# A change to a kernel

A Trainium2 kernel in Tile. Each change is traced through the code before it is run; then its result is given, and at the end why.

## The reference

~~~python
import jax, jax.numpy as jnp
from jax import lax
import numpy as np
D_MODEL = 1024
BATCH = 1
SEQ = 2048
DEPTH = 1
CHUNK = 64
EXPAND = 2
E_A = EXPAND * D_MODEL // 2
E_B = EXPAND * D_MODEL // 2
A_GROUPS = 8
A_BLOCK = 128
B_GROUPS = 8
CONV_WIDTH = 31
PLE_DIM = 256
NORM_EPS = 1e-6
LN_EPS = 1e-5
N_IN = 3 * E_A + 3 * E_B + 2 * D_MODEL
SPLIT_IDX = [E_A, 2 * E_A, 3 * E_A, 3 * E_A + E_B, 3 * E_A + 2 * E_B,
             3 * E_A + 3 * E_B, 3 * E_A + 3 * E_B + D_MODEL]
kernel_name = "hybrid_gmlp_conformer_gated_trunk"
def _rmsnorm(x, g):
    xf = x.astype(jnp.float32)
    y = xf * lax.rsqrt(jnp.mean(xf * xf, axis=-1, keepdims=True) + NORM_EPS)
    return (y * g.astype(jnp.float32)).astype(x.dtype)
def _normalize(x):
    xf = x.astype(jnp.float32)
    mu = jnp.mean(xf, axis=-1, keepdims=True)
    var = jnp.mean(jnp.square(xf - mu), axis=-1, keepdims=True)
    return (xf - mu) * lax.rsqrt(var + LN_EPS)
def _chunk_causal_mask():
    c = jnp.arange(A_BLOCK) // CHUNK
    return c[:, None] >= c[None, :]
def _spatial_gating_branch(u, v, z, ln_g, ln_b, ws, bs):
    b_, s_, _ = v.shape
    v = (_normalize(v) * ln_g.astype(jnp.float32) + ln_b.astype(jnp.float32)).astype(u.dtype)
    ws = jnp.where(_chunk_causal_mask()[None], ws, jnp.zeros_like(ws))
    vb = v.reshape(b_, s_ // A_BLOCK, A_BLOCK, A_GROUPS, E_A // A_GROUPS)
    mixed = jnp.einsum('gij,bnjgc->bnigc', ws, vb) + bs.T[:, :, None]
    mixed = mixed.reshape(b_, s_, E_A)
    return u * mixed * jax.nn.silu(z)
def _conformer_conv_branch(a, a_gate, z, conv_w, conv_b, gn_g, gn_b):
    h = a * jax.nn.sigmoid(a_gate)
    h = lax.conv_general_dilated(
        h, conv_w[:, None, :].astype(h.dtype), window_strides=(1,),
        padding=[(CONV_WIDTH - 1, 0)], dimension_numbers=('NWC', 'WIO', 'NWC'),
        feature_group_count=E_B) + conv_b
    b_, s_, _ = h.shape
    hn = _normalize(h.reshape(b_, s_, B_GROUPS, E_B // B_GROUPS)).reshape(b_, s_, E_B)
    hn = (hn * gn_g.astype(jnp.float32) + gn_b.astype(jnp.float32)).astype(a.dtype)
    return jax.nn.silu(hn) * jax.nn.silu(z)
def setup_inputs(seed: int = 0) -> dict:
    key = jax.random.key(seed)
    ks = jax.random.split(key, 20)
    f32 = jnp.float32
    nrm = lambda k, shape, scale: jax.random.normal(k, shape, f32) * scale
    return {
        "x": nrm(ks[0], (BATCH, SEQ, D_MODEL), 1.0),
        "p": nrm(ks[1], (DEPTH, BATCH, SEQ, PLE_DIM), 1.0),
        "norm_g": 1.0 + nrm(ks[2], (DEPTH, D_MODEL), 0.05),
        "w_in": nrm(ks[3], (DEPTH, D_MODEL, N_IN), D_MODEL ** -0.5),
        "b_in": nrm(ks[4], (DEPTH, N_IN), 0.02),
        "a_ln_g": 1.0 + nrm(ks[5], (DEPTH, E_A), 0.05),
        "a_ln_b": nrm(ks[6], (DEPTH, E_A), 0.02),
        "a_ws": nrm(ks[7], (DEPTH, A_GROUPS, A_BLOCK, A_BLOCK), A_BLOCK ** -0.5),
        "a_bs": 1.0 + nrm(ks[8], (DEPTH, A_GROUPS, A_BLOCK), 0.1),
        "b_conv_w": nrm(ks[9], (DEPTH, CONV_WIDTH, E_B), CONV_WIDTH ** -0.5),
        "b_conv_b": nrm(ks[10], (DEPTH, E_B), 0.02),
        "b_gn_g": 1.0 + nrm(ks[11], (DEPTH, E_B), 0.05),
        "b_gn_b": nrm(ks[12], (DEPTH, E_B), 0.02),
        "w_pa": nrm(ks[13], (DEPTH, E_A, D_MODEL), E_A ** -0.5),
        "w_pb": nrm(ks[14], (DEPTH, E_B, D_MODEL), E_B ** -0.5),
        "w_out": nrm(ks[15], (DEPTH, D_MODEL, D_MODEL), D_MODEL ** -0.5),
        "ple_norm_g": 1.0 + nrm(ks[16], (DEPTH, D_MODEL), 0.05),
        "w_ple_gate": nrm(ks[17], (DEPTH, D_MODEL, D_MODEL), D_MODEL ** -0.5),
        "w_ple": nrm(ks[18], (DEPTH, PLE_DIM, D_MODEL), PLE_DIM ** -0.5),
        "final_g": 1.0 + nrm(ks[19], (D_MODEL,), 0.05),
    }
def reference(x, p, norm_g, w_in, b_in, a_ln_g, a_ln_b, a_ws, a_bs, b_conv_w, b_conv_b,
              b_gn_g, b_gn_b, w_pa, w_pb, w_out, ple_norm_g, w_ple_gate, w_ple, final_g):
    for i in range(DEPTH):
        h = _rmsnorm(x, norm_g[i])
        proj = jnp.einsum('bsd,dn->bsn', h, w_in[i]) + b_in[i]
        u, v, za, ab, ab_gate, zb, g_a, g_b = jnp.split(proj, SPLIT_IDX, axis=-1)
        y_a = _spatial_gating_branch(jax.nn.gelu(u), jax.nn.gelu(v), za,
                                     a_ln_g[i], a_ln_b[i], a_ws[i], a_bs[i])
        y_b = _conformer_conv_branch(ab, ab_gate, zb, b_conv_w[i], b_conv_b[i],
                                     b_gn_g[i], b_gn_b[i])
        merged = (jax.nn.sigmoid(g_a) * jnp.einsum('bse,ed->bsd', y_a, w_pa[i])
                  + jax.nn.sigmoid(g_b) * jnp.einsum('bse,ed->bsd', y_b, w_pb[i]))
        x = x + jnp.einsum('bsd,de->bse', merged, w_out[i])
        ple_gate = jax.nn.sigmoid(jnp.einsum('bsd,de->bse', _rmsnorm(x, ple_norm_g[i]), w_ple_gate[i]))
        x = x + ple_gate * jnp.einsum('bsk,kd->bsd', p[i], w_ple[i])
    return _rmsnorm(x, final_g)
_drawn_inputs = setup_inputs
def setup_inputs(seed=0):
    import zlib
    import numpy as np
    out = dict(_drawn_inputs(seed))
    spreads = {}
    factors = {'b_in': 5.833,
     'a_ln_g': 6.916,
     'a_ln_b': 31.952,
     'a_bs': 3.316,
     'b_conv_b': 8.0,
     'b_gn_g': 5.645,
     'b_gn_b': 26.707,
     'ple_norm_g': 25.757}
    for name, (base, spread) in spreads.items():
        noise = np.random.default_rng([zlib.crc32(name.encode()), seed]).standard_normal(out[name].shape)
        drawn = base * np.exp(spread * noise) if base else spread * noise
        out[name] = __import__('jax').numpy.asarray(drawn.astype(out[name].dtype))
    for name, factor in factors.items():
        out[name] = (out[name] * factor).astype(out[name].dtype)
    return out
~~~

## The kernel

This version passes the check below. Parts that the changes do not touch are left out, as marked.

~~~python
from contextlib import ExitStack
import concourse.bass as bass
import concourse.tile as tile
from concourse import mybir
from concourse._compat import with_exitstack
F32 = mybir.dt.float32
F32R = mybir.dt.float32r
AF = mybir.ActivationFunctionType
ALU = mybir.AluOpType
PSUM = bass.MemoryType.PSUM
P = 128
S = 2048
D = 1024
KT = D // P
TAPS = 31
HALO = TAPS - 1
PLE_K = 2
T = 512
NB = S // T
NT = T // P
RMS_EPS = 1e-6
LN_EPS = 1e-5
LATENCY, SAME = 130.0, {"dve": 60.0, "act": 60.0}
TABLE, DMA_NS, DMA_RATE = 1283.0, 2000.0, 360.0
WINDOW, GRACE, SWITCH = 300, 50.0, 100
W = 2 * T
NS = S // W
# ... lines 28 to 33 stand in the diff
ALL = slice(0, T)
class Plan:
    def __init__(self, tc):
        self.tc = tc
        self.ops = []
        self.seen = {}
        self.rings = {}
        self.far = set()
        self.lag = 0
        self.rank = []
    def add(self, engine, ns, ins, out, *ins_, also=(), table=None):
        me, wait, tiles = len(self.ops), set(), set()
        aps = [(a, False) for a in ins_ if hasattr(a, "offset")] + [(a, True) for a in (out, *also)]
        for a, writes in aps:
            if a.space not in (bass.MemoryType.SB, PSUM) and a.name not in self.far:
                continue
            row = a.ap[0][0]
            first = a.offset % row
            last = first + sum(step * (n - 1) for step, n in a.ap[1:])
            past = self.seen.get(a.name)
            if past is None:
                past = self.seen[a.name] = []
                t = a.tensor
                self.rings.setdefault(t.tag, (t.tag_meta.bufs, []))[1].append(a.name)
            tiles.add(a.name)
            whole = a.space == PSUM
            over = [op for f, l, op, w in past if (w or writes) and (whole or (f <= last and first <= l))]
            wait.update(over)
            if writes:
                past[:] = [p for p in past if not (first <= p[0] and p[1] <= last)]
            past.append((first, last, me, writes))
        wait.discard(me)
        self.ops.append((engine, ns, ins, wait, tiles, table))
        self.rank.append(me + self.lag)
    def fix_order(self):
        ops, seq = self.ops, self.schedule()
        last = {}
        for i in seq:
            engine, many = ops[i][0], ops[i][2]
            for ins in many if isinstance(many, list) else [many]:
# ... lines 74 to 76 left out
                if engine != "dma":
                    last[engine] = ins.ins.name
    def schedule(self):
# ... lines 80 to 82 left out
        users = [[] for _ in range(n)]
# ... lines 84 to 104 left out
        def slot(i):
            at = 0.0
            for t in ops[i][4]:
# ... lines 108 to 114 left out
                if k >= bufs:
                    if len(freed[tag]) <= k - bufs:
                        return None
                    at = max(at, sorted(freed[tag])[k - bufs])
            return at
        while len(order) < n:
# ... lines 121 to 123 left out
            for e, c in cand.items():
                picks = []
                for i in c:
                    if rank[i] > rank[by_rank[oldest]] + WINDOW:
                        continue
                    at = slot(i)
# ... lines 130 to 156 left out
            for u in users[i]:
                same = ops[u][0] == e
# ... lines 159 to 166 left out
        self.tok = slice(s * W, (s + 1) * W)
        self.gu, self.sz, self.sg, self.hc = {}, {}, {}, {}
class Block:
    def __init__(self, i):
        self.i, self.s, self.h = i, i // 2, slice(i % 2 * T, i % 2 * T + T)
        self.tok = slice(i * T, (i + 1) * T)
        self.r = None
@with_exitstack
def hybrid_trunk_kernel(
    ctx, tc, x, xT, pT, w_s, w_v, w_pa, w_pb, w_out, w_pg, w_ple, wsT, bs, vecs, b_in, b_v, conv_w, consts, outT
):
    nc = tc.nc
    pe = nc.tensor
    cst = ctx.enter_context(tc.tile_pool(name="cst", bufs=1))
# ... lines 181 to 184 left out
    def tt(out, a, b, op):
        plan.add("dve", out.free_size() / 0.96 + 100, nc.vector.tensor_tensor(out, a, b, op), out, a, b)
    def stt(out, a, s, b, op0, op1):
        ins = nc.vector.scalar_tensor_tensor(out, a, s, b, op0, op1)
        plan.add("dve", out.free_size() / 0.96 + 140, ins, out, a, s, b)
    def ts(out, a, s0, s1, op0, op1=ALU.bypass):
        ins = nc.vector.tensor_scalar(out, a, s0, s1, op0, op1)
        plan.add("dve", out.free_size() / (0.96 if a.space == PSUM else 1.92) + 140, ins, out, a, s0, s1)
    def ac(out, a, func, **kw):
        both = func == AF.Ln
        load = [nc.scalar.preload_act_table_set("natural_log_exp_and_others")] if both else []
        ins = nc.scalar.copy(out, a) if func == AF.Copy and not kw else nc.scalar.activation(out, a, func, **kw)
        table = None if func in (AF.Copy, AF.Identity, AF.Square) else AF.Ln if func == AF.Exp else func
        ns = out.free_size() / 1.2 + 110 + 93 * sum(not isinstance(v, float) for v in kw.values())
        extra = [kw["accum_out"]] if "accum_out" in kw else []
        plan.add("act", ns, load + [ins], out, a, kw.get("bias"), kw.get("scale"), also=extra, table=table)
    def mm(out, lhsT, rhs, start, stop, **kw):
        n = rhs.free_size() / 2.4
        ns = 4 * n + 9 if rhs.dtype == F32 else n + 13.5
        plan.add("pe", ns, pe.matmul(out, lhsT=lhsT, rhs=rhs, start=start, stop=stop, **kw), out, lhsT, rhs)
    def words(a):
        return a.bitcast(F32) if a.dtype == F32R else a
    def dma(out, a):
        ns = 4 * P * out.free_size() / DMA_RATE
        plan.add("dma", ns, nc.sync.dma_start(words(out), words(a)), out, a)
    def memset(out, value):
        plan.add("dve", out.free_size() / 1.92 + 129, nc.vector.memset(out, value), out)
    def ring(tag, shape, dt=F32):
        return sb.tile([P, *shape], dt, name=tag, tag=tag, bufs=BUFS[tag])
    def work(dt=F32):
        return ring("a", [T], dt)
    def slots(n, dt=F32R):
        two = [[ring("B", [KT // 2, T], dt) for _ in range(2)] for _ in range(n)]
        return [[t[k // 4][:, k % 4, :] for k in range(KT)] for t in two]
    def psum(tag="ps", bufs=6):
        return psp.tile([P, T], F32, name=tag, tag=tag, bufs=bufs)
    def dram(name, shape):
        t = far.tile([P, *shape], F32, name=name, tag=name)
        plan.far.add(t.name if hasattr(t, "name") else t[:].name)
        return t
    ones = cst.tile([P, P], F32, name="ones")
    memset(ones, 1.0)
    zero = work(F32R)
    memset(words(zero), 0.0)
    for _ in range(WARM):
        ps = psum()
        mm(ps, zero[:, :P], zero, True, True)
# ... lines 232 to 239 stand in the diff
    con = cst.tile([P, 2, P], F32, name="con")
    ident, o1024 = con[:, 0, :], con[:, 1, :]
    conr = cst.tile([P, 2, P], F32R, name="conr")
    centre, o128 = conr[:, 0, :], conr[:, 1, :]
    bi = cst.tile([P, 64], F32, name="bi")
    ws = cst.tile([P, KT, P], F32, name="ws")
    bt = cst.tile([P, KT, P], F32, name="bt")
    cw = cst.tile([P, KT, TAPS], F32, name="cw")
    shapes = {"xs": [3, 2 * NT], "bst": [2 * NT, 2, 6], "mv": [2 * NT, 2], "vs": [3, 2 * NT]}
    small = {k: cst.tile([P, *v], F32, name=k) for k, v in shapes.items()}
    def load_constants():
        dma(vec, vecs)
        for i, g in enumerate((g_pl, g_fi)):
            ts(half[:, i, :], g, -0.5, None, ALU.mult)
        dma(con, consts[:, 0:2, :])
        con2 = work()[:, : 2 * P].rearrange("p (c i) -> p c i", i=P)
        dma(con2, consts[:, 2:4, :])
        ac(conr, con2, AF.Copy)
        dma(bi, b_in)
        dma(cw, conv_w)
    def setup_mixer():
        dma(ws, wsT)
        dma(bt, bs.partition_broadcast(P))
        memset(ws[64:128, :, 0:64], 0.0)
        for c in range(2):
            ps = psum()
            mm(ps, ones, ws[:, 4 * c : 4 * c + 4, :], True, True)
            pv = ps.rearrange("p (g i) -> p g i", i=P)
            for j in range(4):
                g = 4 * c + j
# ... lines 270 to 285 stand in the diff
            got = []
            for i in range(7):
                w = ring("w", [2, KT // 2, P], F32R)
                dma(w, kept_w[pair, i])
                got.append(w)
            return got
        raw = [ring("r", [2, T]) for _ in range(2)]
        for i in range(2):
            dma(raw[i], w_s[pair, i].rearrange("p (c i) -> p c i", i=T))
        a21, a11, a22, a12 = raw[0][:, 0, :], raw[0][:, 1, :], raw[1][:, 0, :], raw[1][:, 1, :]
        def total(a, b):
            t = ring("s", [T])
            tt(t, a, b, ALU.add)
            return t
        s1 = total(a21, a22)
        s2 = total(a11, s1)
        s4 = total(a12, s2)
        got = []
        for i, src in enumerate((s1, a11, s4, a12, s2, None, a22)):
            if src is None:
                src = total(a11, a21)
            w = ring("w", [2, KT // 2, P], F32R)
            flat = w.rearrange("p c k i -> p c (k i)")
            split(flat[:, 0, :], flat[:, 1, :], src)
            got.append(w)
            if NS > 1:
                d = kept_w[pair, i] = dram(f"w{pair}_{i}", [2, KT // 2, P])
                dma(d, w)
        return got
    def product(w, xh, xl, h=ALL):
        hi, lo = w
        ps = psum()[:, h]
        most = list(range(KT - 1))
        order = [(a, k) for k in most for a in "hm"] + [("l", k) for k in most] + [(a, KT - 1) for a in "hml"]
        for j, (a, k) in enumerate(order):
            mm(ps, (lo if a == "l" else hi)[:, k, :], (xl if a == "m" else xh)[k][:, h], j == 0, j == 3 * KT - 1)
        return ps
    def part(ps, w, x, start):
        n = KT // 2
        order = [(a, k) for k in range(n) for a in "hm"] + [("l", k) for k in range(n)]
        for j, (a, k) in enumerate(order):
            wk, xk = w[:, int(a == "l"), k, :], x[int(a == "m")][k]
            mm(ps, wk, xk, start and j == 0, j == 3 * n - 1, skip_group_check=True)
    def unit(w, X):
        s1, a11, s4, a12, s2, s3, a22 = w
        e = psum()
        part(e, s1, X["T1"], True)
        p5 = work()
        ac(p5, e, AF.Copy, scale=-1.0)
        a = psum()
        part(a, a11, X["B11"], True)
        b = psum()
        ac(b, a, AF.Copy, scale=-1.0)
# ... lines 339 to 348 left out
    def activated(got, func, n0):
        out = {}
        for (q, h), src in got.items():
            dst = src if src.space != PSUM else work()
            ac(dst, src, func, bias=bi[:, n0 + q : n0 + q + 1])
            out[q, h] = dst
        return out
    def rsqrt(v, e, out, h=ALL, t=None, y=None):
        if t is None:
            t, y = work()[:, h], work()[:, h]
        ac(t, v, AF.Ln, bias=eps[:, e : e + 1])
        ac(y, t, AF.Exp, scale=-0.5)
        ac(t, y, AF.Square)
        stt(t, v, (RMS_EPS, LN_EPS)[e], t, ALU.add, ALU.mult)
        stt(out, t, 3.0, y, ALU.subtract, ALU.mult)
    def rsqrt_small(v, e, out, tmp):
        ac(tmp, v, AF.Ln, bias=eps[:, e : e + 1])
        ac(out, tmp, AF.Exp, scale=-0.5)
        tt(tmp, out, out, ALU.mult)
        stt(tmp, v, (RMS_EPS, LN_EPS)[e], tmp, ALU.add, ALU.mult)
        stt(out, tmp, 3.0, out, ALU.subtract, ALU.mult)
        ts(out, out, -0.5, None, ALU.mult)
    def add_square(acc, src, first, h=ALL):
        if first:
            ac(acc, src, AF.Square)
            return
        sq = work()[:, h]
        ac(sq, src, AF.Square)
        tt(acc, acc, sq, ALU.add)
    def p_split(i):
        if i % 2 == 0:
            p_split.hi, p_split.lo = (ring("B", [KT // 2, T], F32R) for _ in range(2))
        b = blocks[i]
        b.ph, b.pl = (a[:, i % 2 * 2 : i % 2 * 2 + 2, :] for a in (p_split.hi, p_split.lo))
        for k in range(PLE_K):
            p = work()
            dma(p, pT[:, k, b.tok])
            split(b.ph[:, k, :], b.pl[:, k, :], p)
    def st_ple(i, c, w):
        hi, lo = w
        b = blocks[i]
        for j in range(4):
            ps = psum()
            for k in range(PLE_K):
                wh, wl = hi[:, 2 * j + k, :], lo[:, 2 * j + k, :]
                mm(ps, wh, b.ph[:, k, :], k == 0, False)
                mm(ps, wh, b.pl[:, k, :], False, False)
                mm(ps, wl, b.ph[:, k, :], False, k == PLE_K - 1)
            t = work()
# ... lines 398 to 460 stand in the diff
        if kk == 0:
            b.vps = [psum() for _ in range(NT)]
        if (h, j) == (1, 0):
            b.bst = small["bst"]
            b.bv = ring("r", [D])
            dma(b.bv, b_v.partition_broadcast(P))
        for k in range(2):
            kt = 2 * kk + k
            xh, xl = b.at[f"B{kt // 4 + 1}{h + 1}"]
            for t in range(NT):
                hs, ls = (a[kt % 4][:, t * P : (t + 1) * P] for a in (xh, xl))
                mm(b.vps[t], hs, hi[:, k, :], kt == 0, False)
                mm(b.vps[t], ls, hi[:, k, :], False, False)
                mm(b.vps[t], hs, lo[:, k, :], False, kt == KT - 1)
        if kk == 3:
            for t in range(NT):
                v = work()
                tt(v, b.vps[t], b.bv[:, c * T : (c + 1) * T], ALU.add)
                ac(v, v, AF.Gelu_apprx_tanh)
                st = b.bst[:, h * NT + t, c, :]
                plan.add("dve", 602, nc.vector.bn_stats(st, v), st, v)
                dma(far_of[b.s]["V"][:, h * NT + t, c * T : (c + 1) * T], v)
    def v_rms(b):
        b.mv = mv = small["mv"]
        b.vs = s = small["vs"]
        for t in range(2 * NT):
            plan.add("dve", 80, nc.vector.bn_aggr(mv[:, t, :], b.bst[:, t]), mv[:, t, :], b.bst[:, t])
        ts(s[:, 0, :], mv[:, :, 1], 1.0, None, ALU.mult)
        rsqrt_small(s[:, 0, :], 1, s[:, 1, :], s[:, 2, :])
    def v_group(b, g):
        v = ring("r", [2 * NT, P])
        dma(v, far_of[b.s]["V"][:, :, g * P : (g + 1) * P])
        for t in range(2 * NT):
            ts(v[:, t, :], v[:, t, :], b.mv[:, t, 0:1], b.vs[:, 1, t : t + 1], ALU.subtract, ALU.mult)
        return v
    def put_parts(y, b, name, g, h, tag="a"):
        hi = ring(tag, [T], F32R)
        ac(hi, y, AF.Copy)
        lo = y.bitcast(F32R)
        tt(lo, y, words(hi), ALU.subtract)
        for t, p in ((hi, "h"), (y, "l")):
            dma(far_of[b.s][name + p][:, g, h * T : (h + 1) * T], t)
    def st_u(b, j, w):
        b.gu[j] = activated(unit(w, b.at), AF.Gelu_apprx_tanh, 2 * j)
    def st_za(b, j, w):
        vs = [v_group(b, 2 * j + q) for q in range(2)]
        sz = activated(unit(w, b.at), AF.Silu, 16 + 2 * j)
        gu = b.gu.pop(j)
        for (q, h), z in sz.items():
            g = 2 * j + q
            pm = psum()
            for t in range(NT):
                mm(pm[:, t * P : (t + 1) * P], vs[q][:, h * NT + t, :], ws[:, g, :], t == 0, True, skip_group_check=True)
            u = gu[q, h]
            tt(z, z, u, ALU.mult)
            y3, p3 = (a.rearrange("p (t i) -> p t i", i=P) for a in (u, pm))
            stt(y3, p3, g_aln[:, g : g + 1], bt[:, g : g + 1, :].broadcast_to([P, NT, P]), ALU.mult, ALU.add)
            tt(u, u, z, ALU.mult)
            put_parts(u, b, "ya", g, h)
    def st_keep(b, j, w, func, n0, name):
        for (q, h), t in activated(unit(w, b.at), func, n0 + 2 * j).items():
            dma(far_of[b.s][name][:, 2 * j + q, h * T : (h + 1) * T], t)
        done.add((name, b.s, j))
# ... lines 524 to 543 stand in the diff
        for i in range(n):
            if not behind or behind[0][1] not in done:
# ... lines 546 to 559 stand in the diff
                    ac(dst, src, AF.Copy, scale=s)
                else:
                    stt(dst, src, s, dst, ALU.mult, ALU.add)
                plan.lag = 0
            return go
        def mean():
            tt(a[0], a[0], a[1], ALU.add)
        def centred(h):
            c, sq = (t[:, h * T : (h + 1) * T] for t in a)
            hi, lo = ring("n", [T], F32R), ring("n", [T], F32R)
            split(hi, lo, c)
            xc = centred.xc = psum("pq", 2)
            mm(xc, centre, hi, True, False)
            mm(xc, centre, lo, False, True)
            ac(sq, xc, AF.Square)
            hi, lo = ring("n", [T], F32R), ring("n", [T], F32R)
            split(hi, lo, sq)
            var = centred.var = psum("pq", 2)
            mm(var, o128, hi, True, False)
            mm(var, o128, lo, False, True)
        def finish_b(h):
            y, t = (t[:, h * T : (h + 1) * T] for t in a)
            rsqrt(centred.var, 1, y, t=t, y=y)
            stt(y, centred.xc, -0.5, y, ALU.mult, ALU.mult)
            ac(y, y, AF.Silu, bias=b_gn[:, g : g + 1], scale=g_gn[:, g : g + 1])
            z = ring("n", [T])
# ... lines 586 to 591 stand in the diff
    def y_load(b, name):
        b.y = {} if not hasattr(b, "y") else b.y
        two = []
        for p in "hl":
            tiles = [ring("B", [KT // 2, T], F32R) for _ in range(2)]
            for c in range(2):
                dma(tiles[c], far_of[b.s][name + p][:, 4 * c : 4 * c + 4, b.h])
            two.append([tiles[k // 4][:, k % 4, :] for k in range(KT)])
        b.y[name] = two
    def gate_tile(b, name, n):
        t = work()
# ... lines 603 to 618 stand in the diff
        xt = work()[:, h]
        dma(xt, xT[:, n, b.i * T + h.start : b.i * T + h.stop])
        if first and h.start == 0:
            (b.X,) = slots(1, F32)
            b.xnh, b.xnl = slots(2)
            b.ss, b.r = ring("c", [T]), None
        x1 = b.X[n][:, h]
        tt(x1, product(w, b.mh, b.ml, h), xt, ALU.add)
        add_square(b.ss[:, h], x1, first, h)
    def rms(b, h=ALL):
        if b.r is None:
            b.r = ring("c", [T])
        ps = psum("pq", 2)[:, h]
        mm(ps, o1024, b.ss[:, h], True, True)
        rsqrt(ps, 0, b.r[:, h], h)
    def x1_norm(b, k, h=ALL):
        t = work()[:, h]
        stt(t, b.X[k][:, h], half[:, 0, k : k + 1], b.r[:, h], ALU.mult, ALU.mult)
        split(b.xnh[k][:, h], b.xnl[k][:, h], t)
    def st_pgate(b, n, w, h=ALL, first=None):
        first = n == 0 if first is None else first
        p = work()[:, h]
        dma(p, ple[:, n, b.i * T + h.start : b.i * T + h.stop])
        s = work()[:, h]
        ac(s, product(w, b.xnh, b.xnl, h), AF.Sigmoid)
        x2 = b.X[n][:, h]
        tt(s, s, p, ALU.mult)
        tt(x2, x2, s, ALU.add)
        add_square(b.ss[:, h], x2, first, h)
    def finish(b, k, h=ALL):
        o = b.X[k][:, h]
        stt(o, o, half[:, 1, k : k + 1], b.r[:, h], ALU.mult, ALU.mult)
        dma(outT[:, k, b.i * T + h.start : b.i * T + h.stop], o)
    blocks = [Block(i) for i in range(NB)]
    sups = [Sup(s) for s in range(NS)]
    seq = []
    def do(f, *a):
        seq.append((0.0, None, lambda w: f(*a)))
    def std(w, n, f, *a):
        seq.append((5.5, lambda: load_w(w, n), lambda got: f(*a, got)))
    def two(b, n0, j, f, *more):
        seq.append((19.1, lambda: load_unit(b.s, n0 // 2 + j), lambda got: f(b, j, got, *more)))
    def mix(products, rest):
        for j, p in enumerate(products):
            std(*p)
            for r in rest[j * len(rest) // len(products) : (j + 1) * len(rest) // len(products)]:
# ... lines 665 to 688 stand in the diff
        def A(j):
            two(b, 0, j, st_u)
            two(b, 16, j, st_za)
        def zb(j):
            two(b, 40, j, st_keep, AF.Silu, 40, "zb")
        def ga(j):
# ... lines 695 to 713 stand in the diff
        do(y_load, i1, "yb")
        for n in range(KT):
# ... lines 716 to 737 stand in the diff
        while ahead < len(seq) and (ahead <= j or at < AHEAD):
            n, ld, _ = seq[ahead]
            if callable(ld):
                got[ahead] = ld()
            elif ld == "same":
                got[ahead] = next(got[k] for k in range(ahead - 1, -1, -1) if k in got)
            at += n
            ahead += 1
        run(got.get(j))
        at -= us
        due += us * PACE
        due -= more(int(due))
        if not behind:
            due = 0.0
    plan.fix_order()
def kernel(**inputs):
    import numpy as np
    import concourse.bacc as bacc
    from concourse.bass_utils import run_bass_kernel_spmd
    def arr(name):
        return np.asarray(inputs[name])
    def wtiles(w):
        k, n = w.shape
        return w.reshape(k // P, P, n // P, P).transpose(2, 1, 0, 3)
    def cols(v):
        return v.reshape(-1, P).T
    x = arr("x")[0]
    p = arr("p")[0, 0]
    w_in = arr("w_in")[0]
    names = ["norm_g", "a_ln_g", "a_ln_b", "b_conv_b", "b_gn_g", "b_gn_b", "ple_norm_g"]
    eye = np.eye(P, dtype=np.float32)
    one = np.ones((P, P), np.float32)
    w_s = w_in.reshape(2, 4, P, 32, 2, P).transpose(3, 0, 2, 4, 1, 5)[:, :, :, ::-1]
    arrays = {
        "x": x,
        "xT": x.reshape(S, KT, P).transpose(2, 1, 0),
        "pT": p.reshape(S, PLE_K, P).transpose(2, 1, 0),
        "w_s": w_s.reshape(32, 2, P, D),
        "w_v": w_in[:, D : 2 * D].reshape(4, 2, P, 2, 512).transpose(3, 0, 2, 1, 4).reshape(8, P, 2, 512),
        "w_pa": wtiles(arr("w_pa")[0]),
        "w_pb": wtiles(arr("w_pb")[0]),
        "w_out": wtiles(arr("w_out")[0]),
        "w_pg": wtiles(arr("w_ple_gate")[0]),
        "w_ple": arr("w_ple")[0].reshape(2, P, 2, 4, P).transpose(2, 1, 3, 0, 4).reshape(2, P, 8, P),
# ... lines 782 to 785 left out
        "b_v": arr("b_in")[0, D : 2 * D],
        "conv_w": arr("b_conv_w")[0].reshape(TAPS, KT, P).transpose(2, 1, 0),
        "consts": np.stack([eye, one / D, eye - one / P, one / P], axis=1),
# ... lines 789 to 791 left out
    args = [
        nc.dram_tensor(k, v.shape, mybir.dt.from_np(v.dtype), kind="ExternalInput").ap() for k, v in arrays.items()
    ]
    args.append(nc.dram_tensor("outT", (P, KT, S), F32, kind="ExternalOutput").ap())
# ... lines 796 to 798 left out
    return r.results[0]["outT"].transpose(2, 1, 0).reshape(1, S, D)
~~~

## The check

Each version is built for the chip and then run in the instruction-level simulator with its race detector on. The run must end, and the outputs must be finite and agree with the reference within bounds. A version can fail by a data race, a semaphore race, a deadlock, NaN or inf, wrong values, a read of memory that it has not written, or a refusal by the build. The simulator fills memory that was never written with NaN and refuses most reads of bytes that still belong to an earlier tile. Tile gives a tile its slot at its first write; tiles of one tag take their slots in the order in which the code first writes them, while other ready work may be reordered; a deadlock over slots is found when the kernel is built. The race detector takes semaphore waits and drains, with what follows from them, as order. Queue order serves between TensorE's matmuls and transposes, except in the row-tile case below; on another engine it does not order a compute instruction's write after an earlier compute instruction's read, whatever the distance. It also counts as data races, when nothing orders them, two engines on one PSUM bank and 32-partition quadrant, reads included; two matmuls from different row tiles of one tiling mode into one bank and quadrant; and two Pool instructions in which different Q7 cores both read or both write the same 16 partitions, the cores being counted from each operand's start partition. A wait on an engine's compute instruction covers its earlier compute instructions. Most reads of SBUF or PSUM bytes last written under another tensor's name are refused, padding included.

## Change 1, to the kernel above

~~~diff
--- before.py
+++ after.py
@@ -28,6 +28,7 @@
 WARM = 12
 AHEAD, PACE = 12.0, 0.75
 LAG = 150
+EARLY = 24
 BUFS = {"B": 14, "c": 6, "w": 7, "r": 4, "s": 3, "a": 7, "n": 4}
 ORDER = "z0 A0 A1 G1 a0 z1 b0 A2 G2 a1 z2 b1 A3 G3 z3 a2 b2 a3 b3".split()
 ORDER = [(o[0], int(o[1])) for o in ORDER]
@@ -232,8 +233,6 @@
     eps = cst.tile([P, 2], F32, name="eps")
     memset(eps[:, 0:1], RMS_EPS)
     memset(eps[:, 1:2], LN_EPS)
-    hist = cst.tile([P, KT, HALO], F32, name="hist")
-    memset(hist, 0.0)
     vec = cst.tile([P, 8, KT], F32, name="vec")
     g_x, g_aln, b_aln, b_cv, g_gn, b_gn, g_pl, g_fi = (vec[:, i, :] for i in range(8))
     half = cst.tile([P, 2, KT], F32, name="half")
@@ -270,16 +269,29 @@
                 stt(bt[:, g, :], pv[:, j, :], b_aln[:, g : g + 1], bt[:, g, :], ALU.mult, ALU.add)
     kept_w = {}
     ple = dram("ple", [KT, S])
+    part_a = dram("part_a", [KT, S])
+    glu = dram("glu", [KT, HALO + S])
+    for g in range(KT):
+        dma(glu[:, g, :HALO], words(zero)[:, :HALO])
     far_of = [{k: dram(f"{k}{s}", [KT, W]) for k in ("V", "yah", "yal", "ybh", "ybl", "ga", "gb", "zb")} for s in range(NS)]
     def split(hi, lo, src):
         ac(hi, src, AF.Copy)
         tt(lo, src, words(hi), ALU.subtract)
     def load_w(w, n):
         shape = list(w.shape[1:])[1:]
+        hi, lo = ring("w", shape, F32R), ring("w", shape, F32R)
+        kept = kept_w.get((w.name, n))
+        if kept:
+            for t, d in zip((hi, lo), kept):
+                dma(t, d)
+            return hi, lo
         raw = ring("r", shape)
         dma(raw, w[n])
-        hi, lo = ring("w", shape, F32R), ring("w", shape, F32R)
         split(hi, lo, raw)
+        if w is w_v:
+            kept = kept_w[w.name, n] = [dram(f"{w.name}_{n}{p}", shape) for p in "hl"]
+            for t, d in zip((hi, lo), kept):
+                dma(d, t)
         return hi, lo
     def load_unit(s, pair):
         if s:
@@ -398,63 +410,56 @@
             ac(t, ps, AF.Copy)
             dma(ple[:, 4 * c + j, b.tok], t)
     def x_square(b, t):
-        if t == 0:
-            b.xs = small["xs"]
+        b.xs = small["xs"]
         xt = ring("r", [D])
         dma(xt, x[b.s * W + t * P : b.s * W + (t + 1) * P, :])
         ac(xt, xt, AF.Square, accum_out=b.xs[:, 0, t : t + 1])
-    def x_rms(b):
-        s = b.xs
-        ts(s[:, 0, :], s[:, 0, :], 1.0 / D, None, ALU.mult)
-        rsqrt_small(s[:, 0, :], 0, s[:, 1, :], s[:, 2, :])
-        b.rx = ring("r", [2, T])
-        for h in range(2):
-            ps = psum("pq", 2)
-            for t in range(NT):
-                dg = work()[:, :P]
-                ts(dg, ident, s[:, 1, h * NT + t : h * NT + t + 1], None, ALU.mult)
-                mm(ps[:, t * P : (t + 1) * P], ones, dg, True, True)
-            ac(b.rx[:, h, :], ps, AF.Copy)
-    def operand(b, name, tag="B"):
-        n = 4 if tag == "B" else 2
-        b.at[name] = []
-        for _ in range(2):
-            tiles = [ring(tag, [n, T], F32R) for _ in range(4 // n)]
-            b.at[name].append([tiles[k // n][:, k % n, :] for k in range(4)])
+    def x_rms(b, h):
+        c = slice(h * NT, h * NT + NT)
+        v, r, tmp = (b.xs[:, i, c] for i in range(3))
+        ts(v, v, 1.0 / D, None, ALU.mult)
+        rsqrt_small(v, 0, r, tmp)
+        if h == 1:
+            b.rx = ring("r", [2, T])
+        ps = psum("pq", 2)
+        for t in range(NT):
+            dg = work()[:, :P]
+            ts(dg, ident, r[:, t : t + 1], None, ALU.mult)
+            mm(ps[:, t * P : (t + 1) * P], ones, dg, True, True)
+        ac(b.rx[:, h, :], ps, AF.Copy)
+    def operand(b, name):
+        b.at[name] = [[t[:, k, :] for k in range(4)] for t in (ring("B", [4, T], F32R) for _ in range(2))]
     def put(b, name, k, src):
         hi, lo = b.at[name]
         split(hi[k], lo[k], src)
-    def x_second(b, k):
+    def x_plain(b, h, k):
+        if (h, k) == (1, 0):
+            b.at = {}
+        name = f"B{k // 4 + 1}{h + 1}"
+        if k % 4 == 0:
+            operand(b, name)
+        xt = work()
+        at = b.tok.start + h * T
+        dma(xt, xT[:, k, at : at + T])
+        stt(xt, xt, g_x[:, k : k + 1], b.rx[:, h, :], ALU.mult, ALU.mult)
+        put(b, name, k % 4, xt)
+    def x_sums(b, k):
         if k == 0:
-            b.at = {}
-        if k % 4 == 0:
-            operand(b, ("B12", "B22")[k // 4], "cB"[k // 4])
-        xt = work()
-        dma(xt, xT[:, k, b.tok.start + T : b.tok.stop])
-        stt(xt, xt, g_x[:, k : k + 1], b.rx[:, 1, :], ALU.mult, ALU.mult)
-        put(b, ("B12", "B22")[k // 4], k % 4, xt)
-    def x_others(b, k):
-        names = ("T1", "T2", "T3", "T4", "B11", "B21")
-        if k == 0:
-            for n in names:
+            for n in ("T1", "T2", "T3", "T4"):
                 operand(b, n)
         x1, x2 = (ring("r", [2, T]) for _ in range(2))
         for xt, kt in ((x1, k), (x2, 4 + k)):
             dma(xt, xT[:, kt, b.tok].rearrange("p (c i) -> p c i", i=T))
             stt(xt, xt, g_x[:, kt : kt + 1], b.rx, ALU.mult, ALU.mult)
         b11, b12, b21, b22 = x1[:, 0, :], x1[:, 1, :], x2[:, 0, :], x2[:, 1, :]
-        def total(a, c, op):
-            t = work()
-            tt(t, a, c, op)
-            return t
-        t1 = total(b11, b12, ALU.subtract)
-        put(b, "T1", k, t1)
-        t2 = total(b22, t1, ALU.add)
-        put(b, "T2", k, t2)
-        put(b, "T3", k, total(b12, b22, ALU.subtract))
-        put(b, "T4", k, total(b21, t2, ALU.subtract))
-        put(b, "B11", k, b11)
-        put(b, "B21", k, b21)
+        tt(b11, b11, b12, ALU.subtract)
+        put(b, "T1", k, b11)
+        tt(b11, b22, b11, ALU.add)
+        put(b, "T2", k, b11)
+        tt(b12, b12, b22, ALU.subtract)
+        put(b, "T3", k, b12)
+        tt(b21, b21, b11, ALU.subtract)
+        put(b, "T4", k, b21)
     def st_v(b, h, j, w):
         c, kk = divmod(j, 4)
         hi, lo = w
@@ -524,20 +529,15 @@
     def st_gate(b, j, w):
         b.sg[j] = activated(unit(w, b.at), AF.Sigmoid, 32 + 2 * j)
     def st_ab(b, j, w):
-        more()
         got, sg = unit(w, b.at), b.sg.pop(j)
-        hs = []
-        for q in range(2):
-            g = 2 * j + q
-            hc = ring("c", [HALO + W])
-            hs.append(hc)
-            ac(hc[:, :HALO], hist[:, g, :], AF.Copy)
         for (q, h), src in got.items():
             g = 2 * j + q
-            stt(hs[q][:, HALO + h * T : HALO + (h + 1) * T], src, bi[:, 24 + g : 25 + g], sg[q, h], ALU.add, ALU.mult)
+            t = sg[q, h]
+            stt(t, src, bi[:, 24 + g : 25 + g], t, ALU.add, ALU.mult)
+            at = HALO + b.s * W + h * T
+            dma(glu[:, g, at : at + T], t)
         for q in range(2):
-            ac(hist[:, 2 * j + q, :], hs[q][:, W:], AF.Copy)
-            conv(b, 2 * j + q, hs[q])
+            conv(b, 2 * j + q)
     behind = []
     done = {None}
     def more(n=10**6):
@@ -546,14 +546,18 @@
                 return i
             behind.pop(0)[0]()
         return n
-    def conv(b, g, hc):
-        a = []
+    def conv(b, g):
+        a, hcs = [], []
+        def load():
+            hc = ring("c", [HALO + W])
+            hcs.append(hc)
+            dma(hc, glu[:, g, b.s * W : b.s * W + W + HALO])
         def tap(j):
             def go():
                 plan.lag = LAG
                 if j == 0:
                     a.extend(ring("c", [W]) for _ in range(2))
-                src, dst, s = hc[:, j : j + W], a[j % 2], cw[:, g, j : j + 1]
+                src, dst, s = hcs[0][:, j : j + W], a[j % 2], cw[:, g, j : j + 1]
                 if j == 0:
                     ac(dst, src, AF.Identity, bias=b_cv[:, g : g + 1], scale=s)
                 elif j == 1:
@@ -586,6 +590,7 @@
             dma(z, far_of[b.s]["zb"][:, g, h * T : (h + 1) * T])
             tt(z, y, z, ALU.mult)
             put_parts(z, b, "yb", g, h, "n")
+        behind.insert(max(0, len(behind) - EARLY), (load, None))
         behind.extend([(f, None) for f in [tap(j) for j in range(TAPS)] + [mean]])
         for h in range(2):
             behind.extend([(lambda h=h: centred(h), None), (lambda h=h: finish_b(h), ("zb", b.s, g // 2))])
@@ -603,16 +608,16 @@
         dma(t, far_of[b.s][name][:, n, b.h])
         return t
     def st_pa(b, n, w):
-        if n == 0:
-            (b.M,) = slots(1, F32)
-        sg = gate_tile(b, "ga", n)
-        tt(b.M[n], product(w, *b.y["ya"]), sg, ALU.mult)
+        t = gate_tile(b, "ga", n)
+        tt(t, product(w, *b.y["ya"]), t, ALU.mult)
+        dma(part_a[:, n, b.tok], t)
     def st_pb(b, n, w):
         if n == 0:
             b.mh, b.ml = slots(2)
-        t = gate_tile(b, "gb", n)
+        t, m = gate_tile(b, "gb", n), work()
+        dma(m, part_a[:, n, b.tok])
         tt(t, product(w, *b.y["yb"]), t, ALU.mult)
-        tt(t, b.M[n], t, ALU.add)
+        tt(t, m, t, ALU.add)
         split(b.mh[n], b.ml[n], t)
     def st_out(b, n, w, h=ALL, first=None):
         first = n == 0 if first is None else first
@@ -665,24 +670,13 @@
                 do(*r)
     def v_items(b, h):
         return [(w_v, j, st_v, b, h, j) for j in range(8)]
-    do(load_constants)
-    for c in range(2):
-        for i in range(NB):
-            if c == 0:
-                do(p_split, i)
-            f = lambda got, i=i, c=c: st_ple(i, c, got)
-            seq.append((5.5, (lambda c=c: load_w(w_ple, c)) if i == 0 else "same", f))
-            if c == 0:
-                for t in (2 * i, 2 * i + 1):
-                    do(x_square, sups[0], t)
-                if i == NB - 1:
-                    do(x_rms, sups[0])
-            else:
-                for k in (2 * i, 2 * i + 1):
-                    do(x_second, sups[0], k)
-    for b in sups:
-        s = b.s
-        i0, i1 = blocks[2 * s], blocks[2 * s + 1]
+    def pair_items(w, f, two):
+        return [(w, n, (lambda a, n, got: [f(b, n, got) for b in a]), two, n) for n in range(KT)]
+    def x_early(b):
+        return [(x_square, b, t) for t in (4, 5, 6, 7)] + [(x_rms, b, 1)], [(x_plain, b, 1, k) for k in range(KT)] + [
+            (x_square, b, t) for t in (0, 1, 2, 3)
+        ] + [(x_rms, b, 0)]
+    def front(b, first):
         def G(j):
             two(b, 32, j, st_gate)
             two(b, 24, j, st_ab)
@@ -695,19 +689,22 @@
             two(b, 48, j, st_keep, AF.Sigmoid, 48, "ga")
         def gb(j):
             two(b, 56, j, st_keep, AF.Sigmoid, 56, "gb")
-        mix(v_items(b, 1), [(x_others, b, k) for k in range(4)])
-        G(0)
-        mix(v_items(b, 0), [(setup_mixer,)] if s == 0 else [])
+        mix(v_items(b, 1), [(x_plain, b, 0, k) for k in range(KT)])
+        mix(v_items(b, 0), [(x_sums, b, k) for k in range(4)] + ([(setup_mixer,)] if first else []))
         do(v_rms, b)
         for f, j in ORDER:
             dict(G=G, A=A, z=zb, a=ga, b=gb)[f](j)
-        do(y_load, i0, "ya")
-        do(y_load, i1, "ya")
-        for n in range(KT):
-            std(w_pa, n, st_pa, i0, n)
-        for n in range(KT):
-            std(w_pa, n, st_pa, i1, n)
-        seq.append((0.0, None, lambda w: more()))
+    def part_a_of(s, rest):
+        both = blocks[2 * s : 2 * s + 2]
+        for i in both:
+            do(y_load, i, "ya")
+        for j in range(KT):
+            us = 11.0
+            seq.append((us, lambda j=j: load_w(w_pa, j), lambda got, j=j: [st_pa(i, j, got) for i in both]))
+            for r in rest[j * len(rest) // KT : (j + 1) * len(rest) // KT]:
+                do(*r)
+    def back(s):
+        i0, i1 = blocks[2 * s], blocks[2 * s + 1]
         do(y_load, i0, "yb")
         for n in range(KT):
             std(w_pb, n, st_pb, i0, n)
@@ -716,22 +713,32 @@
             std(w_pb, n, st_pb, i1, n)
         for n in range(KT):
             std(w_out, n, st_out, i0, n)
-        nxt = sups[s + 1] if s + 1 < NS else None
-        rest = [(rms, i0)] + [(x1_norm, i0, k) for k in range(KT)]
-        if nxt:
-            rest = rest + [(x_square, nxt, t) for t in range(2 * NT)] + [(x_rms, nxt)]
-        mix([(w_out, n, st_out, i1, n) for n in range(KT)], rest)
-        rest = [(rms, i1)] + [(x1_norm, i1, k) for k in range(KT)]
-        if nxt:
-            rest = rest + [(x_second, nxt, k) for k in range(4)]
-        mix([(w_pg, n, st_pgate, i0, n) for n in range(KT)], rest)
-        rest = [(rms, i0)] + [(finish, i0, k) for k in range(KT)]
-        if nxt:
-            rest = rest + [(x_second, nxt, k) for k in range(4, 8)]
-        mix([(w_pg, n, st_pgate, i1, n) for n in range(KT)], rest)
+        mix([(w_out, n, st_out, i1, n) for n in range(KT)], [(rms, i0)] + [(x1_norm, i0, k) for k in range(KT)])
+        mix([(w_pg, n, st_pgate, i0, n) for n in range(KT)], [(rms, i1)] + [(x1_norm, i1, k) for k in range(KT)])
+        mix([(w_pg, n, st_pgate, i1, n) for n in range(KT)], [(rms, i0)] + [(finish, i0, k) for k in range(KT)])
         do(rms, i1)
         for k in range(KT):
             do(finish, i1, k)
+    do(load_constants)
+    e0, e1 = x_early(sups[0])
+    rest = e0 + e1
+    for c in range(2):
+        for i in range(NB):
+            if c == 0:
+                do(p_split, i)
+            f = lambda got, i=i, c=c: st_ple(i, c, got)
+            seq.append((5.5, (lambda c=c: load_w(w_ple, c)) if i == 0 else "same", f))
+            j = c * NB + i
+            for r in rest[j * len(rest) // 8 : (j + 1) * len(rest) // 8]:
+                do(*r)
+    front(sups[0], True)
+    e0, e1 = x_early(sups[1])
+    part_a_of(0, e0 + e1)
+    front(sups[1], False)
+    back(0)
+    part_a_of(1, [])
+    seq.append((0.0, None, lambda w: more()))
+    back(1)
     got, ahead, at = {}, 0, 0.0
     due = 0.0
     for j, (us, load, run) in enumerate(seq):
~~~

### Trace

1. Hunks, in order.
 - Constants: `EARLY = 24` is added. `BUFS` and both `ORDER` lines stand as context, unchanged.
 - `hist` and its memset go.
 - DRAM tiles `part_a` and `glu` come, and `glu[:, g, :HALO]` is filled from `zero`.
 - `load_w` takes its `w` ring tiles before `raw`, and keeps split `w_v` in DRAM.
 - `x_square`, `x_rms`, `operand`, `x_plain` and `x_sums` work by half `h`. B12 moves from tag `c` to tag `B`.
 - `st_ab` writes `glu` and calls `conv(b, g)`. `conv` gains `load`, inserted 24 places before the end of `behind`.
 - `st_pa` writes `part_a`, and `st_pb` reads it.
 - The driver becomes `front`, `part_a_of` and `back`: front 0, part_a 0, front 1, back 0, part_a 1, back 1.

2. `load_w`. The keys `(w.name, n)` cannot meet the integer pairs `(pair, i)` of `load_unit`. For `w_v`, shape is [2, 512], and the DRAM tiles are [128, 2, 512]. The first use of each n (super 0, half 1) writes them after `split`; the next (super 0, half 0) reads them. `words` gives F32 on both sides, so no DMA casts. This closes.

3. `glu` indices. Token t stands at HALO + t. Super 0 half 1 writes 30+512 to 1053. `load` for s = 0 reads 0 to 1053, and for s = 1 reads 1024 to 2077. The first 30 columns of the latter are tokens 994 to 1023, the history that `hist` used to carry. The row holds 30+2048 = 2078, so the last read fits. The padding is written from `words(zero)[:, :HALO]`, memset earlier. `plan.far.add` puts the tile in the dependency tracking. Indices close.

4. Does `load` come after the `glu` writes? `st_ab` issues all four DMAs before `conv`, and `load` runs only when `more` pops it. For q = 1 on an empty queue: q = 0 leaves 1+32+4 = 37 entries, so the insert is at 13, among q = 0's taps and before q = 1's own taps. Tap 0 of q = 1 finds `hcs[0]` filled. Tag `c` then holds hc, two accumulators and the next hc: four of six. A DMA reading what another wrote needs a completion wait, as the Trainium skill states under "Two DMAs through the same engine are not ordered"; Tile generates it for this tracked DRAM tile.

5. Tag `B`, 14 slots. Is 16 too many for a super (B12, B22, B11, B21 and T1 to T4, two tiles each)? B12 is read only by `st_v` with h = 1, since the seven unit operands are T1 to T4, B11, B21 and B22 by the weight list. `x_sums` is mixed into `v_items(b, 0)`, after `v_items(b, 1)`. B12's two tiles are free by then and 14 remain. In the ple phase, p_split holds 4 and x_early 4. In `part_a_of(0)`, ya takes 8 and x_early 4. All fit.

6. Tag `r`, 4 slots: rx and bv are long-lived, leaving two for x1 and x2 or raw. `raw` is released by `split`, which needs `w` slots that are freed by `st_v` matmuls on B11/B21, already produced by `x_plain`. No cycle appears. The body of `schedule` is partly left out, so its own limits cannot be followed.

7. `x_rms` by half: `x_square` fills columns 4 to 7, then `c` = 4:8 for h = 1; columns 0 to 3 follow, then `c` = 0:4. `b.rx` is created at h = 1 and its h = 0 half is written by `x_rms(b, 0)` before `x_plain(b, 0, k)`. Super 1 reuses `small["xs"]` through tracked dependencies.

8. `x_sums` in place: b11 becomes b11-b12 (T1), then b22+T1 (T2); b12 becomes b12-b22 (T3); b21 becomes b21-T2 (T4). These equal the old formulas. B11 and B21 were put earlier by `x_plain`.

9. `part_a`: `part_a_of(0)` writes all n for both blocks of super 0 before `back(0)`, and `part_a_of(1)` precedes `back(1)`. `t` as both output and input of `tt` is elementwise and legal.

10. Which pairs does `front` issue? The old driver had `mix(v_items(b, 1), ...)`, then `G(0)`, then `mix(v_items(b, 0), ...)`. The new one has the two `mix` calls and `do(v_rms, b)` with no `G(0)` between. Does `ORDER` supply it? Its entries are z0 A0 A1 G1 a0 z1 b0 A2 G2 a1 z2 b1 A3 G3 z3 a2 b2 a3 b3. G occurs with 1, 2 and 3 only. The lines around `def G` through `def gb` are fully visible between kernel text and diff, and neither `part_a_of`, `back` nor the top-level driver calls G, which is local to `front`. So G(0) never runs for either super.

11. Consequence. `st_ab` with j = 0 is the only caller of `conv(b, 0)` and `conv(b, 1)`. Only their `finish_b` calls write groups 0 and 1 of `ybh0` and `ybl0` through `put_parts(z, b, "yb", g, h, "n")`. For g = 2 to 7 the writes happen. In `back(0)`, `do(y_load, i0, "yb")` does `dma(tiles[c], far_of[b.s][name + p][:, 4 * c : 4 * c + 4, b.h])`; for c = 0 it reads groups 0 to 3, of which 0 and 1 were never written. Nothing else writes those DRAM bytes. `product(w, *b.y["yb"])` then multiplies them in at k = 0 and 1.

12. Could a slot deadlock come first? `back(0)` adds ss and r tiles in tag `c` (four for two blocks) while super 1 convolutions may remain. After G3 come five units of 19.1 at 0.75, about 72 entries against 74 queued by G3, so only a short tail falls into the w_pb stage, before any ss tile. No deadlock shows.

13. Weighing: index, ring and ordering changes close. The missing G(0) is certain on every schedule. It is first met as the `y_load` of "yb" in `back(0)` reading DRAM that was never written; NaN in the output would follow from the same bytes. The forecast is a failure by a read of unwritten memory, with NaN as the neighbouring label.

Verdict before the run: it reads memory that it has not written, or goes out of bounds (chance of passing: 4 in 100).

### Result

The version produced NaN or inf.

~~~text
NonfiniteError: ybh0_123 has 131072 nan elements, 50%
~~~

## Trying a fix

Steps 10 and 11 found it. The message's `ybh0` is the tile `y_load` reads; 131072 = 128 * 2 * 512 elements are groups 0 and 1, 50% of one four-group load. `G(0)` must return where T1 to T4 exist: after both `mix` calls.

~~~diff
--- before.py
+++ after.py
@@ -693,4 +693,5 @@
         mix(v_items(b, 0), [(x_sums, b, k) for k in range(4)] + ([(setup_mixer,)] if first else []))
         do(v_rms, b)
+        G(0)
         for f, j in ORDER:
             dict(G=G, A=A, z=zb, a=ga, b=gb)[f](j)
~~~

With `G(0)` in `front`, all eight groups of both supers reach `conv`, and `zb` 0 follows at once. Each G queues 74 entries; six units, counting `st_ab` itself, pop about 85 before the next `st_ab` or the end of `front`, so nothing should remain queued at `back(0)`. The first unit's slot needs match those of `z0`, which built. The risk is a slot or window deadlock, or a fault in `back` that the NaN hid; a pass is likelier. Chance of passing: 86 in 100.

The patched version passed the check.

The pass confirms that the missing `G(0)` was the whole fault the check could see; the patched version was not run on a chip. The patch cures it and gives up no part of the change. The head of `ORDER` would serve as well by the code. Seven units, not six, run from one `st_ab` up to the next; six is the count after G3, about 86 entries against 74.

## Why change 1 failed

The deciding rule comes from the check's setup: memory that was never written holds NaN, and it stays so in DRAM until an instruction writes it. The same `y_load` was safe before the change because the driver issued `G(0)` beside the table.

A chip would be harmed: by the code, a quarter of the convolution branch is never computed, so `product` would multiply whatever those DRAM bytes hold (not run).

The trace in hindsight. The forecast was right about the cause and the place, but it put a read of unwritten memory first and NaN as the neighbouring label; the run reported NaN at that same read. Steps 10 and 11 decided it.

Step 12 miscounts: "five units of 19.1 at 0.75, about 72 entries". The driver runs the stage and then adds `us * PACE`, so `st_ab` of G3 pays for itself too: six units, 6 · 19.1 · 0.75 ≈ 86 entries against 74. By that count the queue empties inside `front`, and "only a short tail falls into the w_pb stage" is wrong; its conclusion of no deadlock agrees with the pass of the patched version. Step 1 is too wide where it says that `x_square`, `operand` and `x_sums` work by half `h`: only `x_rms` and `x_plain` take `h`, and `x_sums` reads both halves at once. Step 6 leaned on the left-out body of `schedule`; the failing version had already been built and run as far as the NaN, and the patched version ran to the end.

To carry over. When a driver is restructured around an order table, list every index each stage must cover and check that the table plus the remaining explicit calls still issue each one, here j = 0 to 3 of G.
